# A change to a kernel

A Trainium2 kernel in raw Bass for eight cores. Each change is traced through the code before it is run; then its result is given, and at the end why.

## The inputs

From the reference program:

~~~python
D_MODEL = 1024
BATCH = 2
SEQ = 16384
DEPTH = 2
DEC_BATCH = 8
DEC_SEQ = 16
PAST_LEN = 1024
CHUNK = 64
WINDOW = 128
N_WIN_CHUNKS = WINDOW // CHUNK
HEAD_DIM = 64
N_Q_HEADS = 8
N_KV_HEADS = 2
GROUP = N_Q_HEADS // N_KV_HEADS
ATTN_WIDTH = N_Q_HEADS * HEAD_DIM
KV_WIDTH = N_KV_HEADS * HEAD_DIM
POOL_WINDOWS = (2, 4, 8, 16)
N_POOL_GROUPS = 4
POOL_WIDTH = 512
POOL_GROUP_DIM = POOL_WIDTH // N_POOL_GROUPS
POOL_MAXW = max(POOL_WINDOWS)
POOL_HIST = POOL_MAXW - 1
N_BRANCHES = 2
IN_WIDTH = ATTN_WIDTH + 2 * KV_WIDTH + POOL_WIDTH + N_BRANCHES * D_MODEL
D_FF = 2816
CONV_WIDTH = 3
CONV_HIST = CONV_WIDTH - 1
EPS = 1e-6
NEG_INF = -1e30
kernel_name = "hybrid_streaming_swa_pool_convffn_step"
def setup_inputs(seed: int = 0) -> dict:
    key = jax.random.key(seed)
    ks = jax.random.split(key, 24)
    def nrm(k, shape, scale):
        return jax.random.normal(k, shape, jnp.float32) * scale
    return {
        'x_prompt': nrm(ks[0], (BATCH, SEQ, D_MODEL), 1.0),
        'x_sample': nrm(ks[1], (DEC_BATCH, DEC_SEQ, D_MODEL), 1.0),
        'cache_k': nrm(ks[2], (DEPTH, DEC_BATCH, WINDOW, N_KV_HEADS, HEAD_DIM), 1.0),
        'cache_v': nrm(ks[3], (DEPTH, DEC_BATCH, WINDOW, N_KV_HEADS, HEAD_DIM), 1.0),
        'state_pool': nrm(ks[4], (DEPTH, DEC_BATCH, POOL_HIST, POOL_WIDTH), 1.0),
        'state_conv': nrm(ks[5], (DEPTH, DEC_BATCH, CONV_HIST, 2 * D_FF), 1.0),
        'norm_mix': 1.0 + nrm(ks[6], (DEPTH, D_MODEL), 0.05),
        'w_in': nrm(ks[7], (DEPTH, D_MODEL, IN_WIDTH), D_MODEL ** -0.5),
        'q_norm': 1.0 + nrm(ks[8], (DEPTH, HEAD_DIM), 0.05),
        'k_norm': 1.0 + nrm(ks[9], (DEPTH, HEAD_DIM), 0.05),
        'sinks': nrm(ks[10], (DEPTH, N_Q_HEADS), 1.0),
        'w_pool': nrm(ks[11], (DEPTH, N_POOL_GROUPS, POOL_GROUP_DIM, POOL_GROUP_DIM), POOL_GROUP_DIM ** -0.5),
        'pool_scale': 1.0 + nrm(ks[12], (DEPTH, POOL_WIDTH), 0.05),
        'w_br_attn': nrm(ks[13], (DEPTH, ATTN_WIDTH, D_MODEL), ATTN_WIDTH ** -0.5),
        'w_br_pool': nrm(ks[14], (DEPTH, POOL_WIDTH, D_MODEL), POOL_WIDTH ** -0.5),
        'gate_bias': nrm(ks[15], (DEPTH, N_BRANCHES, D_MODEL), 0.01),
        'w_out': nrm(ks[16], (DEPTH, D_MODEL, D_MODEL), D_MODEL ** -0.5),
        'norm_ffn': 1.0 + nrm(ks[17], (DEPTH, D_MODEL), 0.05),
        'w_up': nrm(ks[18], (DEPTH, D_MODEL, 2 * D_FF), D_MODEL ** -0.5),
        'conv_w': nrm(ks[19], (DEPTH, CONV_WIDTH, 2 * D_FF), CONV_WIDTH ** -0.5),
        'conv_b': nrm(ks[20], (DEPTH, 2 * D_FF), 0.01),
        'w_down': nrm(ks[21], (DEPTH, D_FF, D_MODEL), D_FF ** -0.5),
    }
~~~

## The kernel

This version passes the check below. Parts that the changes do not touch are left out, as marked.

~~~python
from contextlib import ExitStack
import numpy as np
import concourse.bass as bass
import concourse.mybir as mybir
from concourse.bass_utils import run_bass_kernel_spmd
F32 = mybir.dt.float32
BF16 = mybir.dt.bfloat16
ACTF = mybir.ActivationFunctionType
ALU = mybir.AluOpType
NCORES = 8
D = 1024
OWN_TILES = 32
# ... lines 13 to 29 left out
OFF_G = {"n1": 0, "nk": 0, "n2": 8}
# ... lines 31 to 34 left out
UNITS = (["kv", "pin", "q", "ya"] + [f"g{i}" for i in range(4)] + ["out0", "out1"] + [f"up{f}" for f in range(11)]
         + [f"dn{m}" for m in range(8)] + ["wb"])
UIDX = {u: i for i, u in enumerate(UNITS)}
NU = len(UNITS)
def usize(u):
    return 2048 if u == "kv" else 2816 if u[:2] == "dn" else UEL
# ... lines 41 to 71 left out
class Waits:
# ... lines 73 to 75 left out
    def wait_ge(self, sem, value):
        if value > self.seen.get(sem.num, 0):
            self.seen[sem.num] = value
            self.e.wait_ge(sem, value)
# ... lines 80 to 84 left out
def make_items():
    items = []
    for l in range(2):
# ... lines 88 to 99 left out
        for gi, tiles in enumerate(takes):
            it = len(items)
            lead = gi == 0
            c = 0
            for i, t in enumerate(tiles):
                t.update(ti=i, col=c, l=l, it=it, lead=lead)
                c += t["n"]
            c0 = TS if lead else 0
            items.append(dict(tiles=tiles, it=it, l=l, lead=lead, final=(gi == len(takes) - 1), N=c, c0=c0, p0=p0, np=c - c0,
                              b=it % 2, hid="s" if lead else "p",
                              segs=[(0, TS, "s"), (TS, c, "p")] if lead else [(0, c, "p")],
                              own0=(HALO_TILES * 128 - p0 + c0) if lead else None,
# ... lines 112 to 114 left out
def build_nc():
# ... lines 116 to 148 left out
    with es:
# ... lines 150 to 237 left out
        wscaled = ev("wscaled")
        events = [v for b in range(2) for v in x_in[b] + x_out[b]] + w_in + w_cast + w_back + w_dram + [
            xs_in, xk_in, xs_out, wp_in, c_bones, c_cache, c_pv, c_hv, c_bias, c_hist, st_k, st_v, st_p, st_c, st_cp,
            c_mem, c_hv64, a_tab, squared, summed, rooted, normed, ksquared, krooted, knormed, headsq, headrs, part_v,
            state_a, carried, laid, biased, recip, pooled_s, pooled, gated, mixed, conv_a, conv_v, histed, edged, gelud,
            acted, acted_v, edge_c, added, wscaled]
        items = make_items()
        NI = len(items)
        def pvc(l, off, n=1):
            return pv[:, l * PVL + off: l * PVL + off + n]
# ... lines 248 to 263 stand in the diff
            RELEASE += a_r + c_r + wb_ + d_
        NS = len(STREAM)
        SLOT = {}
        for i, un in enumerate(STREAM):
            SLOT[un] = i if i < NSLOT else SLOT[RELEASE[i - NSLOT]]
        SPOS = {un: i for i, un in enumerate(STREAM)}
        def from_input(un):
            it, u = un
            return u == "wb" or (items[it]["l"] == 0 and it <= UIDX[u] % 3)
        def written_back(un):
            it, u = un
            return u != "wb" and items[it]["l"] == 0 and it == UIDX[u] % 3
        def unit(w, it, u):
            s = SLOT[(it, u)]
            if from_input((it, u)):
                w.wait_ge(w_cast[s].sem, w_cast[s].at(it, u))
            else:
                w.wait_ge(w_in[s].sem, w_in[s].at(it, u))
            return wslot[s]
        def final_job(it, u):
# ... lines 284 to 290 stand in the diff
                return it, "y", 0, 7
            if u == "wb":
                return it, "yb", 3, 1
            if u[0] == "g":
                return it, "g", 0, 2 * int(u[1]) + 1
            if u[:3] == "out":
                return it, "out", 4 * int(u[3]) + 3
            if u[:2] == "up":
                return it, "up", 2 * int(u[2:]) + 1, 1
            return it, "down", int(u[2:])
        def heads_of(g):
            return (["kk"] if g["lead"] else []) + ["k", "q0", "q1", "q2", "q3"]
# ... lines 303 to 311 left out
        for g in items:
            if nxt(g):
                for m in range(8):
                    SQN[(g["it"] + 1, "n1", m)] = len(SQN)
            for m in range(8):
                SQN[(g["it"], "n2", m)] = len(SQN)
        SQAT = {v: k for k, v in SQN.items()}
        NORMS = []
        for g in items:
            if nxt(g):
                NORMS.append((g["it"] + 1, "n1"))
            NORMS.append((g["it"], "n2"))
        def parts_of(t):
# ... lines 325 to 329 left out
            if t["kind"] == "m":
                nh = t["nh"]
                return [dict(o=0, n=TS, nk=TS, qo=0, prev=(kcache[l][:], Vcache[l][:]), cur=own(ti, 0, TS), op=one, oc=one),
                        dict(o=TS, n=nh, nk=128, qo=128 - nh, prev=car[0], cur=car[1], op=hv, oc=hv)]
            if ti == 0:
                prev = car[0]
            elif t["lead"] and ti == 1:
                prev = car[1]
            else:
                prev = own(ti - 1, col - 128, 128)
            hp = t["halo"] or t["first"]
            return [dict(o=0, n=n, nk=n, qo=0, prev=prev, cur=own(ti, col, n), op=hv if hp else one, oc=hv if t["halo"] else one)]
# ... lines 342 to 345 left out
        def pin_pieces(g):
            if g["lead"]:
                return [(0, TS, 16), (TS, g["N"], 32 + TS)]
            return [(0, g["N"], 16)]
        def pin_width(g):
            return g["N"] + (32 if g["lead"] else 16)
        def pe(e):
# ... lines 353 to 366 left out
            def norm_sum_direct(it):
                N = items[it]["N"]
                b = begin(it, "n1")
                for m in range(8):
                    w.wait_ge(squared.sem, squared.at(it, "n1", m))
# ... lines 372 to 381 left out
            def head_ones():
                if pend:
                    n = pend.pop()
                    it, j = HEADAT[n]
                    N = head_cols(n)
                    b = begin(it, "ones", j)
                    w.wait_ge(headsq.sem, headsq.at(n))
                    w.wait_ge(c_bones.sem, c_bones.at(0))
                    e.matmul(out=psb[b][:, 0:N], lhsT=bones[:, :], rhs=hsq[n % 2][:, 0:N], start=True, stop=True).then_inc(P.full[b], 1)
            def head(g, j):
                it, N, xb = g["it"], g["N"], xn[g["b"]]
                ws = unit(w, it, "q" if j[0] == "q" else "kv")
# ... lines 394 to 398 left out
                for k in range(8):
# ... lines 400 to 403 left out
                    else:
                        w.wait_ge(normed.sem, normed.at(it, "n1", k))
                        ins = e.matmul(out=psb[b][:, 0:N], lhsT=wv[:, k, c:c + 128], rhs=xb[:, k, 0:N], start=(k == 0), stop=(k == 7))
                ins.then_inc(P.full[b], 1)
                head_ones()
                pend.append(HEADN[(it, j)])
            def value(g, t):
                it, n = g["it"], t["n"]
                wv = unit(w, it, "kv")[:, 0:2048].rearrange("p (k c) -> p k c", k=8)
                b = begin(it, "v", t["ti"])
                for k in range(8):
                    w.wait_ge(normed.sem, normed.at(it, "n1", k))
                    ins = e.matmul(out=psb[b][0:n, 0:128], lhsT=xn[g["b"]][:, k, t["col"]:t["col"] + n], rhs=wv[:, k, 128:256],
                                   start=(k == 0), stop=(k == 7))
                ins.then_inc(P.full[b], 1)
            def key_value(g, i):
                it = g["it"]
                kb, kc = g["kx"]
                wv = unit(w, it, "kv")[:, 0:2048].rearrange("p (k c) -> p k c", k=8)
# ... lines 423 to 427 left out
            def pin(g, c):
                it, N = g["it"], g["N"]
                wv = unit(w, it, "pin")[:].rearrange("p (k c) -> p k c", k=8)
                b = begin(it, "pin", c)
                for k in range(8):
                    w.wait_ge(normed.sem, normed.at(it, "n1", k))
                    ins = e.matmul(out=psb[b][:, 0:N], lhsT=wv[:, k, c * 128:c * 128 + 128], rhs=xn[g["b"]][:, k, 0:N], start=(k == 0), stop=(k == 7))
                ins.then_inc(P.full[b], 1)
            def key_pin(g):
                it = g["it"]
                kb, kc = g["kx"]
                h0 = kc + 256 - HB[g["l"]] - 16
                wv = unit(w, it, "pin")[:].rearrange("p (k c) -> p k c", k=8)
                b = begin(it, "kpin")
                for c in range(4):
                    for k in range(8):
                        ins = e.matmul(out=psb[b][:, c * 16:c * 16 + 16], lhsT=wv[:, k, c * 128:c * 128 + 128], rhs=xn[kb][:, k, h0:h0 + 16],
                                       start=(k == 0), stop=(k == 7))
                ins.then_inc(P.full[b], 1)
            def branch_map(g):
                it = g["it"]
                wb = unit(w, it, "wb")[:].rearrange("p (g c) -> p g c", g=4)
                w.wait_ge(wscaled.sem, wscaled.at(it))
                for q in range(4):
                    for h in range(2):
                        b = begin(it, "yb", q, h)
                        e.matmul(out=psb[b][:, 0:512], lhsT=wps[:, q, :], rhs=wb[:, q, h * 512:h * 512 + 512], start=True,
                                 stop=True).then_inc(P.full[b], 1)
            def project(g, prev):
                it, tl = g["it"], g["tiles"]
                if g["lead"]:
# ... lines 459 to 474 stand in the diff
                if g["lead"] and prev:
                    branch_map(g)
            def scores(g, ti):
                if ti >= len(g["tiles"]):
                    return
                it, t = g["it"], g["tiles"][ti]
                for j in heads_of(g):
                    taken(it, j)
                w.wait_ge(carried.sem, carried.at(it - 1, "k"))
                w.wait_ge(c_cache.sem, c_cache.at(0))
                for si, s in enumerate(parts_of(t)):
                    n = s["n"]
                    cs = slice(t["col"] + s["o"], t["col"] + s["o"] + n)
                    for X in range(2):
                        kx = s["prev"][0] if X == 0 else s["cur"][0]
# ... lines 490 to 495 left out
            def dens(g, ti):
                if ti >= len(g["tiles"]):
                    return
                it, t = g["it"], g["tiles"][ti]
                b = begin(it, "den", ti)
                w.wait_ge(c_mem.sem, c_mem.at("one"))
                w.wait_ge(c_hv64.sem, c_hv64.at(0))
                dv = psb[b][:].rearrange("p (h q) -> p h q", h=4)
                for si, s in enumerate(parts_of(t)):
                    oo = slice(s["o"], s["o"] + s["n"])
                    for X in range(2):
                        lt = s["op"] if X == 0 else s["oc"]
                        nk = 128 if X == 0 else s["nk"]
                        w.wait_ge(biased.sem, biased.at(it, ti, si, X))
                        for h in range(2):
                            ins = e.matmul(out=dv[64 * h:64 * h + 64, :, oo], lhsT=lt[0:nk, :], rhs=PT[ti % NPTB][0:nk, X, h, :, oo],
                                           start=(X == 0), stop=(X == 1))
                ins.then_inc(P.full[b], 1)
            def outs(g, ti):
                if ti >= len(g["tiles"]):
                    return
                it, t = g["it"], g["tiles"][ti]
# ... lines 518 to 521 left out
                if g["lead"]:
# ... lines 523 to 526 left out
                for s in parts_of(t):
                    oo = slice(s["o"], s["o"] + s["n"])
                    for X in range(2):
                        lt = s["prev"][1] if X == 0 else s["cur"][1]
# ... lines 531 to 536 left out
            def down(g, m):
                it, N = g["it"], g["N"]
                wd = unit(w, it, f"dn{m}")[:, 0:2816].rearrange("p (k c) -> p k c", k=22)
                b = begin(it, "down", m)
                for k in range(22):
                    w.wait_ge(acted.sem, acted.at(it, k))
                    w.wait_ge(acted_v.sem, acted_v.at(it, k))
                    ins = e.matmul(out=psb[b][:, 0:N], lhsT=wd[:, k, :], rhs=actT[:, k, 0:N], start=(k == 0), stop=(k == 21))
                ins.then_inc(P.full[b], 1)
            def attend_first(g):
                scores(g, 0)
                scores(g, 1)
                branch_map(g)
                dens(g, 0)
                scores(g, 2)
                dens(g, 1)
                outs(g, 0)
                scores(g, 3)
                dens(g, 2)
                outs(g, 1)
                dens(g, 3)
# ... lines 558 to 582 stand in the diff
                for m in range(8):
                    wg = unit(w, it, f"g{m // 2}")[:].rearrange("p (k c) -> p k c", k=8)
                    for br in (1, 0):
                        o = (m % 2) * 128 + (256 if br == 0 else 0)
                        b = begin(it, "g", br, m)
                        for k in range(8):
                            ins = e.matmul(out=psb[b][:, 0:N], lhsT=wg[:, k, o:o + 128], rhs=xb[:, k, 0:N], start=(k == 0), stop=(k == 7))
                        ins.then_inc(P.full[b], 1)
                        b = begin(it, "y", br, m)
                        if br:
                            w.wait_ge(pooled.sem, pooled.at(it))
# ... lines 594 to 603 left out
                                ins = e.matmul(out=psb[b][:, 0:N], lhsT=wy[:, k, m * 128:m * 128 + 128], rhs=aT[:, k, 0:N], start=(k == 0), stop=(k == 3))
                        ins.then_inc(P.full[b], 1)
            def out_part(g, m, b, k0, k1):
                it, N = g["it"], g["N"]
                wo = unit(w, it, f"out{m // 4}")[:].rearrange("p (k c) -> p k c", k=8)
                o = (m % 4) * 128
                for k in range(k0, k1):
                    w.wait_ge(mixed.sem, mixed.at(it, k))
                    ins = e.matmul(out=psb[b][:, 0:N], lhsT=wo[:, k, o:o + 128], rhs=mixT[:, k, 0:N], start=(k == 0), stop=(k == 7))
                if k1 == 8:
                    ins.then_inc(P.full[b], 1)
# ... lines 615 to 630 stand in the diff
            def up(g):
                it, N, xb = g["it"], g["N"], xn[g["b"]]
                for j in range(22):
                    wu = unit(w, it, f"up{j // 2}")[:].rearrange("p (k c) -> p k c", k=8)
                    for half in range(2):
                        o = half * 256 + (j % 2) * 128
                        b = begin(it, "up", j, half)
                        for k in range(8):
                            w.wait_ge(normed.sem, normed.at(it, "n2", k))
                            ins = e.matmul(out=psb[b][:, 0:N], lhsT=wu[:, k, o:o + 128], rhs=xb[:, k, 0:N], start=(k == 0), stop=(k == 7))
# ... lines 641 to 645 left out
            for g in items:
# ... lines 647 to 654 left out
                else:
                    for m in range(8):
                        down(g, m)
        def act(e):
# ... lines 659 to 661 left out
            def square(it, ni, m):
# ... lines 663 to 665 left out
                if g["lead"]:
                    w.wait_ge(xs_in.sem, xs_in.at(it))
                if ni == "n2":
# ... lines 669 to 675 left out
            def square_direct(it, m):
# ... lines 677 to 679 left out
                e.activation(out=mixT[:, m, 0:g["N"]], in_=x[g["b"]][:, m, 0:g["N"]], func=ACTF.Square).then_inc(squared.tick(it, "n1", m), 1)
            def root(it, ni):
# ... lines 682 to 685 left out
                pit, pni = NORMS[NORMS.index((it, ni)) - 1] if (it, ni) in NORMS[1:] else (0, "n1")
# ... lines 687 to 701 left out
            def head_root():
                if pend:
                    n = pend.pop()
                    it, j = HEADAT[n]
                    N = head_cols(n)
                    b, u = P.of(it, "ones", j)
                    w.wait_ge(P.full[b], u)
                    if n >= 2:
                        pb, pu = P.of(*HEADAT[n - 2])
                        w.wait_ge(P.free[pb], pu)
                    if j in ("kk", "k") and items[it]["lead"]:
                        w.wait_ge(knormed.sem, knormed.at(it, 7))
                    e.activation(out=srt[n % 2][:, 0:N], in_=psb[b][:, 0:N], func=ACTF.Ln, bias=epst[:, 0:1], scale=1.0).then_inc(P.free[b], 1)
                    w.wait_ge(P.free[b], u)
                    e.activation(out=srt[n % 2][:, 0:N], in_=srt[n % 2][:, 0:N], func=ACTF.Exp, scale=-0.5).then_inc(headrs.tick(n), 1)
            def head(g, j):
                n = HEADN[(g["it"], j)]
                N = head_cols(n)
                b, u = P.of(g["it"], j)
                w.wait_ge(P.full[b], u)
                e.activation(out=hsq[n % 2][:, 0:N], in_=psb[b][:, 0:N], func=ACTF.Square).then_inc(headsq.tick(n), 1)
                head_root()
                pend.append(n)
            def value(g, t):
                it, l, n, ti = g["it"], g["l"], t["n"], t["ti"]
                b, u = P.of(it, "v", ti)
                w.wait_ge(P.full[b], u)
                w.wait_ge(carried.sem, carried.at(it - 1, "v"))
                if is_state(t):
                    h = "s" if t["kind"] == "m" else "p"
                    w.wait_ge(st_v.sem, st_v.at(*state_before(t)))
                    e.activation(out=v32[0:n, :], in_=psb[b][0:n, 0:128], func=ACTF.Copy).then_inc(state_a.tick(it, "v", h), 1)
                e.activation(out=Vw[0:n, ti, :], in_=psb[b][0:n, 0:128], func=ACTF.Copy).then_inc(P.free[b], 1)
# ... lines 735 to 739 left out
            def pin_state(g, c):
                it, l, N = g["it"], g["l"], g["N"]
                for t in g["tiles"]:
                    if is_state(t):
                        h = "s" if t["kind"] == "m" else "p"
                        b, u = P.of(it, "pin", c)
                        w.wait_ge(P.full[b], u)
                        w.wait_ge(st_p.sem, st_p.at(*state_before(t)))
                        c0 = 0 if h == "s" else N - 16
                        e.activation(out=p32[:, c, :], in_=psb[b][:, c0:c0 + 16], func=ACTF.Copy).then_inc(state_a.tick(it, "pin", c), 1)
            def branch_map(g):
                it = g["it"]
                for q in range(4):
                    for h in range(2):
                        b, u = P.of(it, "yb", q, h)
                        w.wait_ge(P.full[b], u)
                        e.activation(out=ybf[:, q, h * 512:h * 512 + 512], in_=psb[b][:, 0:512], func=ACTF.Copy).then_inc(P.free[b], 1)
            def project(g, prev):
                it, tl = g["it"], g["tiles"]
                if g["lead"]:
# ... lines 760 to 774 stand in the diff
                if g["lead"] and prev:
                    branch_map(g)
            def probs(g, ti):
                if ti >= len(g["tiles"]):
                    return
                it, t = g["it"], g["tiles"][ti]
                for si, s in enumerate(parts_of(t)):
                    n = s["n"]
                    oo = slice(s["o"], s["o"] + n)
                    for X in range(2):
                        nk = 128 if X == 0 else s["nk"]
                        for h in range(2):
                            b, u = P.of(it, "sc", ti, si, X, h)
# ... lines 788 to 792 left out
            def recips(g, ti):
                if ti >= len(g["tiles"]):
                    return
                it, n = g["it"], g["tiles"][ti]["n"]
                rv = rden[ti][:, 0:4 * n]
                b, u = P.of(it, "den", ti)
                w.wait_ge(P.free[b], u)
                e.activation(out=rv, in_=rv, func=ACTF.Ln).then_inc(recip.tick(it, ti, "ln"), 1)
                w.wait_ge(recip.sem, recip.at(it, ti, "ln"))
                e.activation(out=rv, in_=rv, func=ACTF.Exp, scale=-1.0).then_inc(recip.tick(it, ti, "ex"), 1)
            def attend_first(g):
                probs(g, 0)
                probs(g, 1)
                branch_map(g)
                probs(g, 2)
                recips(g, 0)
                recips(g, 1)
                probs(g, 3)
                recips(g, 2)
                recips(g, 3)
# ... lines 813 to 820 stand in the diff
                recips(g, 3)
            def gates(g, n):
                it, l, N = g["it"], g["l"], g["N"]
                todo = [(n["it"], "n1", m) for m in range(8)] if n else []
                for m in range(8):
                    ub = m % NGV
                    w.wait_ge(pooled.sem, pooled.at(it))
                    w.wait_ge(mixed.sem, mixed.at(it, m - NGV))
                    for br in (1, 0):
                        b, u = P.of(it, "g", br, m)
# ... lines 831 to 837 left out
            def out_squares(g, n):
                it = g["it"]
                if n:
                    root(n["it"], "n1")
                for m in range(4):
                    square(it, "n2", m)
                if n and n["lead"]:
                    key_root(n["it"])
                for m in range(4, 8):
                    square(it, "n2", m)
                if not n:
                    root(it, "n2")
# ... lines 850 to 877 left out
            root(0, "n1")
# ... lines 879 to 899 left out
        def dve(e):
# ... lines 901 to 915 left out
            def norm(g, ni, m):
                it, l, N, b = g["it"], g["l"], g["N"], g["b"]
                w.wait_ge(rooted.sem, rooted.at(it, ni))
                w.wait_ge(c_pv.sem, c_pv.at(0))
                w.wait_ge(x_in[b][m].sem, x_in[b][m].at(it))
                if ni == "n2":
                    ob, ou = P.of(it, "out", m)
                    w.wait_ge(P.free[ob], ou)
                e.scalar_tensor_tensor(out=xn[b][:, m, 0:N], in0=x[b][:, m, 0:N], scalar=pvc(l, OFF_G[ni] + m, 1), in1=rstd[:, 0:N],
                                       op0=ALU.mult, op1=ALU.mult).then_inc(normed.tick(it, ni, m), 1)
# ... lines 926 to 933 left out
            def head(g, j):
# ... lines 935 to 957 left out
            def pin(g, c):
                it = g["it"]
                b, u = P.of(it, "pin", c)
                w.wait_ge(P.full[b], u)
                w.wait_ge(carried.sem, carried.at(it - 1, "pin"))
                w.wait_ge(pooled.sem, pooled.at(it - 1))
                w.wait_ge(state_a.sem, state_a.at(it, "pin", c))
                pieces = pin_pieces(g)
                for i, (a, z, d) in enumerate(pieces):
                    ins = e.tensor_copy(out=pinT[:, c, d:d + z - a], in_=psb[b][:, a:z])
                    ins.then_inc(P.free[b] if i == len(pieces) - 1 else part_v.tick(it, "pin", c), 1)
            def key_pin(g):
                b, u = P.of(g["it"], "kpin")
                w.wait_ge(P.full[b], u)
                w.wait_ge(pooled.sem, pooled.at(g["it"] - 1))
                e.tensor_copy(out=pinT[:, :, 32:48], in_=psb[b][:, 0:64].rearrange("p (c t) -> p c t", c=4)).then_inc(P.free[b], 1)
            def pool_means(g):
                it, N = g["it"], g["N"]
                w.wait_ge(pooled_s.sem, pooled_s.at(it))
                if g["lead"]:
                    w.wait_ge(c_hv.sem, c_hv.at(0))
                    w.wait_ge(wscaled.sem, wscaled.at(it))
                for q in range(4):
                    b, u = P.of(it, "pin", q)
                    w.wait_ge(P.free[b], u)
                    for (a, z, d) in pin_pieces(g):
                        cuts = [(a, z)]
                        if g["lead"] and a > 0:
# ... lines 986 to 1000 left out
                it, t = g["it"], g["tiles"][ti]
# ... lines 1002 to 1012 left out
            def den(g, ti):
                if ti >= len(g["tiles"]):
                    return
                it, n, l = g["it"], g["tiles"][ti]["n"], g["l"]
                b, u = P.of(it, "den", ti)
                w.wait_ge(P.full[b], u)
                w.wait_ge(a_tab.sem, a_tab.at("sink", l))
                e.tensor_tensor(out=rden[ti][:, 0:4 * n].rearrange("p (h q) -> p h q", h=4),
                                in0=psb[b][:].rearrange("p (h q) -> p h q", h=4)[:, :, 0:n],
                                in1=esink[:, l * 4:l * 4 + 4].unsqueeze(2).to_broadcast([128, 4, n]), op=ALU.add).then_inc(P.free[b], 1)
            def attended(g, ti):
                if ti >= len(g["tiles"]):
                    return
                it, t = g["it"], g["tiles"][ti]
                n = t["n"]
                b, u = P.of(it, "ao", ti)
                w.wait_ge(P.full[b], u)
                w.wait_ge(recip.sem, recip.at(it, ti, "ex"))
                e.tensor_tensor(out=aT[:, :, t["col"]:t["col"] + n], in0=psb[b][:].rearrange("p (h q) -> p h q", h=4)[:, :, 0:n],
                                in1=rden[ti][:, 0:4 * n].rearrange("p (h q) -> p h q", h=4), op=ALU.mult).then_inc(P.free[b], 1)
# ... lines 1033 to 1043 left out
                    for br in (1, 0):
                        b, u = P.of(it, "y", br, m)
                        w.wait_ge(P.free[b], u)
                    e.tensor_tensor(out=mixT[:, m, 0:N], in0=gv[:, 2 * ub, 0:N], in1=gv[:, 2 * ub + 1, 0:N], op=ALU.add).then_inc(mixed.tick(it, m), 1)
            def out_add(g, m):
                it, N, xb = g["it"], g["N"], g["b"]
                b, u = P.of(it, "out", m)
                w.wait_ge(P.full[b], u)
                w.wait_ge(normed.sem, normed.at(it, "n1", m))
                v = x[xb][:, m, 0:N]
                e.tensor_tensor(out=v, in0=psb[b][:, 0:N], in1=v, op=ALU.add).then_inc(P.free[b], 1)
# ... lines 1055 to 1096 stand in the diff
                den(g, 0)
                pool_means(g)
                bias(g, 2)
                den(g, 1)
                attended(g, 0)
                bias(g, 3)
                den(g, 2)
                attended(g, 1)
                den(g, 3)
                attended(g, 2)
                attended(g, 3)
# ... lines 1108 to 1126 left out
            def down_add(g, m):
                it, N, xb = g["it"], g["N"], g["b"]
                b, u = P.of(it, "down", m)
                w.wait_ge(P.full[b], u)
                w.wait_ge(normed.sem, normed.at(it, "n2", m))
                if g["lead"]:
                    f = g["own0"]
                    v = x[xb][:, m, 0:TS]
                    e.tensor_tensor(out=v, in0=psb[b][:, 0:TS], in1=v, op=ALU.add).then_inc(part_v.tick(it, "down", m, 0), 1)
                    v = x[xb][:, m, TS:f]
                    e.scalar_tensor_tensor(out=v, in0=psb[b][:, TS:f], scalar=hvt[:, 0:1], in1=v, op0=ALU.mult,
                                           op1=ALU.add).then_inc(part_v.tick(it, "down", m, 1), 1)
                    v = x[xb][:, m, f:N]
                    e.tensor_tensor(out=v, in0=psb[b][:, f:N], in1=v, op=ALU.add).then_inc(P.free[b], 1)
                else:
# ... lines 1142 to 1167 stand in the diff
            key_squares(0)
            key_norm(items[0])
            for m in range(8):
                norm(items[0], "n1", m)
            project(items[0], None)
            attend_first(items[0])
            for g in items:
                n = nxt(g)
                gates(g)
                out_added(g, n)
# ... lines 1178 to 1182 left out
                else:
                    for m in range(8):
                        down_add(g, m)
# ... lines 1186 to 1215 left out
        CASTS = [(u, p) for u in UNITS if u != "wb" for p in range(4)]
        RPOS = {un: i for i, un in enumerate(RELEASE)}
        def pool(e):
# ... lines 1219 to 1231 left out
            def after(it, u):
                cast_load(e, w, RPOS[(it, u)] + NSLOT)
# ... lines 1234 to 1254 left out
            def pool_sums(g, prev):
                it, W = g["it"], pin_width(g)
                if prev:
                    w.wait_ge(acted_v.sem, acted_v.at(prev["it"], 21))
                    w.wait_ge(acted.sem, acted.at(prev["it"], 19))
                for c in range(4):
                    b, u = P.of(it, "pin", c)
                    w.wait_ge(P.free[b], u)
                if g["lead"]:
                    b, u = P.of(it, "kpin")
                    w.wait_ge(P.free[b], u)
                    w.wait_ge(laid.sem, laid.at(it))
                else:
                    w.wait_ge(carried.sem, carried.at(it - 1, "pin"))
# ... lines 1269 to 1275 left out
            def carry(g):
                if g["final"]:
                    return
                it, t, W = g["it"], g["tiles"][-1], pin_width(g)
                ti, c = t["ti"], t["col"]
                w.wait_ge(pooled_s.sem, pooled_s.at(it, 2))
                e.tensor_copy(out=pinT[:, :, 0:16], in_=pinT[:, :, W - 16:W]).then_inc(carried.tick(it, "pin"), 1)
# ... lines 1283 to 1293 left out
            def edges(g):
# ... lines 1295 to 1299 left out
                w.wait_ge(summed.sem, summed.at(it, "n2", 7))
# ... lines 1301 to 1309 left out
            def convolve(g):
# ... lines 1311 to 1317 left out
                for j in range(22):
# ... lines 1319 to 1326 left out
                    if j % 2:
                        f = j // 2
                        casts(g, 1 if f % 2 else 2)
                        after(it, f"up{f}")
            e.memset(epst[:], EPS).then_inc(c_mem.tick("eps"), 1)
            e.memset(ones[:], 1.0 / D).then_inc(c_mem.tick("ones"), 1)
            cast_load(e, w, 0)
            e.dma_start(out=bones[:], in_=bones_d).then_inc(c_bones.tick(0), 16)
            cast_load(e, w, 1)
            cast_load(e, w, 2)
            e.memset(one64[:], 1.0).then_inc(c_mem.tick("one"), 1)
            for l in range(2):
                e.dma_start(out=kcache[l][:], in_=ckT_d[l]).then_inc(c_cache.tick(1), 16)
                e.dma_start(out=Vcache[l][:], in_=cv_d[l]).then_inc(c_cache.tick(2), 16)
                e.dma_start(out=pinhist[l][:], in_=sph_d[l].rearrange("p (c t) -> p c t", c=4)).then_inc(c_cache.tick(0), 16)
# ... lines 1342 to 1349 stand in the diff
            carry(items[0])
            for g in items:
                it, n = g["it"], nxt(g)
                todo = [(n["it"], "n1", m) for m in range(8)] if n else []
                for m in range(8):
                    for _ in range(0 if m < 3 else 1 if m == 3 else 2):
                        if todo:
                            add_square(*todo.pop(0))
                    if m % 2 == 0:
                        casts(g)
                    elif m < 7:
                        after(it, f"g{m // 2}")
                for u in ("g3", "ya"):
                    after(it, u)
                for m in range(4):
                    add_square(it, "n2", m)
                after(it, "out0")
                for m in range(4, 8):
                    add_square(it, "n2", m)
                after(it, "out1")
# ... lines 1370 to 1376 stand in the diff
                edges(g)
                convolve(g)
                if n:
                    if g["l"] == 0 and n["l"] == 1:
                        casts(g, len(CASTS))
                    pool_sums(n, g)
                    for m in range(4):
                        after(it, f"dn{m}")
                    carry(n)
                    for m in range(4, 8):
                        after(it, f"dn{m}")
        def sp(e):
# ... lines 1389 to 1391 left out
            def after(it, u):
                write_back(e, w, it, u)
                plain_load(e, w, RPOS[(it, u)] + NSLOT)
# ... lines 1395 to 1429 left out
            def store(g, m):
                it, b, l, c0, N, p0 = g["it"], g["b"], g["l"], g["c0"], g["N"], g["p0"]
                db, du = P.of(it, "down", m)
# ... lines 1433 to 1436 left out
                else:
                    f = g["own0"] if g["lead"] else 0
                    o = p0 + f - c0 - HALO_TILES * 128
                    e.dma_start(out=yT_o[rows, o:o + N - f], in_=x[b][:, m, f:N]).then_inc(x_out[b][m].tick(it), 16)
            def store_samples(g):
                l, b = g["l"], g["b"]
                for m in range(8):
                    db, du = P.of(g["it"], "down", m)
# ... lines 1445 to 1447 left out
            def states_out(g):
                it, l = g["it"], g["l"]
                for t in g["tiles"]:
                    if is_state(t):
                        h = "s" if t["kind"] == "m" else "p"
                        w.wait_ge(state_a.sem, state_a.at(it, "pin", 3))
# ... lines 1454 to 1468 left out
                        e.dma_start(out=(cs_o if h == "s" else co_o)[l], in_=hist[(h, l)][:]).then_inc(st_c.tick(it, h), 16)
            load_keys(items[0])
            e.dma_start(out=pv[:], in_=pvec).then_inc(c_pv.tick(0), 16)
            e.dma_start(out=hvt[:], in_=hv_d).then_inc(c_hv.tick(1), 16)
            e.dma_start(out=cfix[:], in_=cfix_d).then_inc(c_hv.tick(0), 16)
            load_samples(items[0])
            for m in range(8):
                load(items[0], m)
            pool_matrix(items[0])
            for X, src in enumerate((biasA_d, biasB_d)):
# ... lines 1479 to 1485 stand in the diff
                load(items[1], m)
            for g in items:
                it, n = g["it"], nxt(g)
                if n and n["lead"]:
                    load_keys(n)
                for u in ("g0", "g1", "g2", "g3", "ya"):
                    after(it, u)
                if n and n["lead"]:
                    pool_matrix(n)
# ... lines 1495 to 1501 stand in the diff
                    states_out(n)
                if it == 2:
                    for l in range(2):
                        e.dma_start(out=vs_o[l, 0:128 - TS, :], in_=cv_d[l, TS:128]).then_inc(st_cp.tick("v", l), 16)
                        e.dma_start(out=kcp_o[l], in_=cktm_d[l, TS:128, :]).then_inc(st_cp.tick("k", l), 16)
                for f in range(11):
                    after(it, f"up{f}")
                conv_out(g)
                far = items[it + 2] if it + 2 < NI else None
                for m in range(8):
                    store(g, m)
                    after(it, f"dn{m}")
                    if far and m > 1 and not g["lead"]:
                        load(far, m - 2)
                if g["lead"]:
                    store_samples(g)
                    w.wait_ge(xs_out.sem, xs_out.at(g["l"]))
                if far:
                    for m in range(0 if g["lead"] else 6, 8):
                        load(far, m)
                    if far["lead"]:
# ... lines 1523 to 1551 left out
def _pack_units(w_in, w_pool, w_br_attn, w_br_pool, w_out, w_up, w_down):
    out = np.zeros((2 * NU, 128, UEL), np.float32)
    for l in range(2):
        wi = w_in[l]
        for u, i in UIDX.items():
            if u == "kv":
                a = _fm(wi[:, 512:768], 8)
            elif u == "pin":
# ... lines 1560 to 1564 left out
            elif u == "wb":
# ... lines 1566 to 1676 left out
~~~

## The check

Each version is built for the chip and then run in the instruction-level simulator with its race detector on. The run must end, and the outputs must be finite and agree with the reference within bounds. A version can fail by a data race, a semaphore race, a deadlock, NaN or inf, wrong values, a read of memory that it has not written, or a refusal by the build. The simulator fills memory that was never written with NaN and refuses most reads of bytes that still belong to an earlier tile.

## Change 1, to the kernel above

~~~diff
--- before.py
+++ after.py
@@ -248,16 +248,16 @@
         def nxt(g):
             return items[g["it"] + 1] if g["it"] + 1 < NI else None
         STREAM, RELEASE = [], []
-        for u in ("kv", "pin", "q", "wb"):
+        for u in ("kv", "q", "pin", "wb"):
             STREAM.append((0, u))
-        for u in ("pin", "q", "kv", "wb"):
+        for u in ("q", "pin", "kv", "wb"):
             RELEASE.append((0, u))
         for g in items:
             it, n = g["it"], nxt(g)
             a_s = [(it, u) for u in ("ya", "g0", "g1", "g2", "g3", "out0", "out1")]
             a_r = [(it, u) for u in ("g0", "g1", "g2", "g3", "ya", "out0", "out1")]
-            c_s = [(it + 1, u) for u in (("kv", "pin", "q") if n and n["lead"] else ("pin", "kv", "q"))] if n else []
-            c_r = [(it + 1, u) for u in ("pin", "q", "kv")] if n else []
+            c_s = [(it + 1, u) for u in ("kv", "q", "pin")] if n else []
+            c_r = [(it + 1, u) for u in ("q", "pin", "kv")] if n else []
             wb_ = [(it + 1, "wb")] if n and n["lead"] else []
             d_ = [(it, f"up{f}") for f in range(11)] + [(it, f"dn{m}") for m in range(8)]
             STREAM += a_s + c_s + wb_ + d_
@@ -284,7 +284,7 @@
             if u == "kv":
                 return it, "v", len(items[it]["tiles"]) - 1
             if u == "pin":
-                return it, "pin", 3
+                return (it, "kpin") if items[it]["lead"] else (it, "pin", 3)
             if u == "q":
                 return it, "q3"
             if u == "ya":
@@ -459,16 +459,19 @@
                     head(g, "kk")
                     key_value(g, 0)
                     key_value(g, 1)
-                    head_ones()
-                    key_pin(g)
+                head(g, "k")
+                head(g, "q0")
                 pin(g, 0)
-                pin(g, 1)
-                pin(g, 2)
+                head(g, "q1")
                 if prev:
                     norm_sum(prev["it"], "n2")
+                pin(g, 1)
+                head(g, "q2")
+                pin(g, 2)
+                head(g, "q3")
                 pin(g, 3)
-                for j in ("k", "q0", "q1", "q2", "q3"):
-                    head(g, j)
+                if g["lead"]:
+                    key_pin(g)
                 for t in tl:
                     value(g, t)
                 head_ones()
@@ -558,25 +561,25 @@
                 outs(g, 2)
                 outs(g, 3)
             def down_attend(g, n):
+                down(g, 0)
                 scores(n, 0)
+                down(g, 1)
                 scores(n, 1)
-                down(g, 0)
+                down(g, 2)
+                dens(n, 0)
                 scores(n, 2)
-                down(g, 1)
-                dens(n, 0)
-                down(g, 2)
+                down(g, 3)
                 outs(n, 0)
                 dens(n, 1)
                 scores(n, 3)
-                down(g, 3)
+                down(g, 4)
                 outs(n, 1)
                 dens(n, 2)
-                down(g, 4)
+                down(g, 5)
                 outs(n, 2)
                 dens(n, 3)
-                down(g, 5)
+                down(g, 6)
                 outs(n, 3)
-                down(g, 6)
                 down(g, 7)
             def gates(g):
                 it, N, xb = g["it"], g["N"], xn[g["b"]]
@@ -615,16 +618,16 @@
             def out_proj(g, n):
                 it = g["it"]
                 bs = []
-                for m in range(3):
+                for m in range(2):
                     bs.append(begin(it, "out", m))
                     out_part(g, m, bs[m], 0, 7)
                 if n:
                     norm_sum(n["it"], "n1")
-                for m in range(3):
+                for m in range(2):
                     out_part(g, m, bs[m], 7, 8)
                 if n and n["lead"]:
                     key_norm_sum(n["it"])
-                for m in range(3, 8):
+                for m in range(2, 8):
                     out_part(g, m, begin(it, "out", m), 0, 8)
                 if not n:
                     norm_sum(it, "n2")
@@ -760,15 +763,17 @@
                     head(g, "kk")
                     key_value(g, 0)
                     key_value(g, 1)
-                    head_root()
+                head(g, "k")
+                head(g, "q0")
                 pin_state(g, 0)
-                pin_state(g, 1)
-                pin_state(g, 2)
+                head(g, "q1")
                 if prev:
                     root(prev["it"], "n2")
+                pin_state(g, 1)
+                head(g, "q2")
+                pin_state(g, 2)
+                head(g, "q3")
                 pin_state(g, 3)
-                for j in ("k", "q0", "q1", "q2", "q3"):
-                    head(g, j)
                 for t in tl:
                     value(g, t)
                 head_root()
@@ -813,8 +818,8 @@
             def attend(g):
                 probs(g, 0)
                 probs(g, 1)
+                recips(g, 0)
                 probs(g, 2)
-                recips(g, 0)
                 recips(g, 1)
                 probs(g, 3)
                 recips(g, 2)
@@ -1055,42 +1060,45 @@
             def out_added(g, n):
                 if n and n["lead"]:
                     key_squares(n["it"])
-                for m in range(3):
-                    out_add(g, m)
-                for m in range(3, 6):
+                out_add(g, 0)
+                out_add(g, 1)
+                for m in range(2, 5):
                     if n:
-                        norm(n, "n1", 2 * m - 6)
-                        norm(n, "n1", 2 * m - 5)
+                        norm(n, "n1", 2 * m - 4)
+                        norm(n, "n1", 2 * m - 3)
                     out_add(g, m)
                 if n:
                     norm(n, "n1", 6)
                     norm(n, "n1", 7)
-                out_add(g, 6)
-                out_add(g, 7)
+                for m in range(5, 8):
+                    out_add(g, m)
                 if n and n["lead"]:
                     key_norm(n)
                 if not n:
                     for m in range(8):
                         norm(g, "n2", m)
             def project(g, prev):
+                def rest(a, z):
+                    if prev:
+                        for m in range(a, z):
+                            norm(prev, "n2", m)
                 if g["lead"]:
                     pool_weights(g)
                     head(g, "kk")
+                pin(g, 0)
+                head(g, "k")
+                pin(g, 1)
+                rest(0, 3)
+                head(g, "q0")
+                rest(3, 5)
+                pin(g, 2)
+                head(g, "q1")
+                rest(5, 8)
+                pin(g, 3)
+                head(g, "q2")
+                if g["lead"]:
                     key_pin(g)
-                for c in range(4):
-                    pin(g, c)
-                if prev:
-                    for m in range(5):
-                        norm(prev, "n2", m)
-                head(g, "k")
-                if prev:
-                    norm(prev, "n2", 5)
-                    norm(prev, "n2", 6)
-                head(g, "q0")
-                if prev:
-                    norm(prev, "n2", 7)
-                for j in ("q1", "q2", "q3"):
-                    head(g, j)
+                head(g, "q3")
             def attend_first(g):
                 bias(g, 0)
                 bias(g, 1)
@@ -1142,26 +1150,26 @@
                     v = x[xb][:, m, 0:N]
                     e.tensor_tensor(out=v, in0=psb[b][:, 0:N], in1=v, op=ALU.add).then_inc(P.free[b], 1)
             def down_attended(g, n):
+                down_add(g, 0)
                 bias(n, 0)
+                down_add(g, 1)
                 bias(n, 1)
-                down_add(g, 0)
+                down_add(g, 2)
+                den(n, 0)
                 bias(n, 2)
-                down_add(g, 1)
-                den(n, 0)
-                down_add(g, 2)
+                down_add(g, 3)
                 attended(n, 0)
                 den(n, 1)
                 bias(n, 3)
-                down_add(g, 3)
+                down_add(g, 4)
                 attended(n, 1)
                 den(n, 2)
-                down_add(g, 4)
+                down_add(g, 5)
                 attended(n, 2)
                 den(n, 3)
-                down_add(g, 5)
-                attended(n, 3)
                 pool_means(n)
                 down_add(g, 6)
+                attended(n, 3)
                 down_add(g, 7)
             w.wait_ge(c_hv.sem, c_hv.at(0))
             e.tensor_copy(out=hv64[:], in_=hvt[:, 0:1].to_broadcast([128, 64])).then_inc(c_hv64.tick(0), 1)
@@ -1342,8 +1350,8 @@
             for i in range(3, NSLOT):
                 cast_load(e, w, i)
             pool_history(items[0])
-            for u in ("pin", "q"):
-                after(0, u)
+            after(0, "q")
+            after(0, "pin")
             pool_sums(items[0], None)
             for u in ("kv", "wb"):
                 after(0, u)
@@ -1370,7 +1378,7 @@
                 if n:
                     if n["lead"]:
                         pool_history(n)
-                    for u in ("pin", "q", "kv"):
+                    for u in ("q", "pin", "kv"):
                         after(n["it"], u)
                     if n["lead"]:
                         after(n["it"], "wb")
@@ -1479,7 +1487,7 @@
                 e.dma_start(out=actF[:, X * 1024:(X + 1) * 1024], in_=src.rearrange("p h q -> p (h q)")).then_inc(c_bias.tick(X), 16)
             for l in range(2):
                 e.dma_start(out=hist[("s", l)][:], in_=scT_d[l]).then_inc(c_hist.tick(l), 16)
-            for u in ("pin", "q", "kv", "wb"):
+            for u in ("q", "pin", "kv", "wb"):
                 after(0, u)
             states_out(items[0])
             for m in range(8):
@@ -1495,7 +1503,7 @@
                 after(it, "out0")
                 after(it, "out1")
                 if n:
-                    for u in ("pin", "q", "kv"):
+                    for u in ("q", "pin", "kv"):
                         after(n["it"], u)
                     if n["lead"]:
                         after(n["it"], "wb")
~~~

### Trace

1. Hunks in order.
   - STREAM/RELEASE swap `pin` and `q` (weight slots).
   - `final_job` maps a lead `pin` to `kpin`.
   - PE `project` interleaves heads and pins, and moves `key_pin` last.
   - PE `down_attend` puts `down(g, 0)` first.
   - `out_proj` holds 2 partial banks, formerly 3.
   - ACT `project` interleaves alike. ACT `attend` moves `recips(g, 0)` before `probs(g, 2)`.
   - DVE `out_added`, `project` and `down_attended` are reordered.
   - The Pool and SP release loops become `q`, `pin`, `kv`.
   - No shape, operand or tensor is new.

2. Weight ring. `SLOT[un] = i if i < NSLOT else SLOT[RELEASE[i - NSLOT]]` pairs the two lists by position. Item 0 streams kv, q, pin, wb and releases q, pin, kv, wb. PE's last uses in a lead come as q3, pin 3, `kpin`, values, then `branch_map`, so the release order follows PE order. Pool runs `after(0, "q")`, `after(0, "pin")`, and later kv and wb. SP runs the same four. In the loop both use `("q", "pin", "kv")`, as `c_r` does. All copies agree.

3. Could a slot be reloaded under `key_pin`? It reads `unit(w, it, "pin")` after `pin(g, 3)`. The old final job would now be too early, but `return (it, "kpin") if items[it]["lead"] else (it, "pin", 3)` names the new last reader. PE matmuls complete in program order per the Trainium skill's TensorE page, so kpin's full count also covers pin 3. For kv, `key_value` and kk precede the values, so `("v", last)` still covers every use. For q, q3 is still last.

4. Lead `project`, PE bank demands in order: kk, kv0, kv1, k, ones-kk, q0, ones-k, pin0, q1, ones-q0, sum-n2, pin1, q2, ones-q1, pin2, q3, ones-q2, pin3, kpin, values, ones-q3. The allocator is left out. Assuming a ring of eight:
   - q1 reuses kk's bank. DVE `head(kk)` needs kk's root, which ACT does in `head(g, "k")`, and ones-kk is already issued.
   - pin1 reuses k's bank. DVE reaches `head(k)` after `pin(g, 0)`, which needs `state_a` pin 0. ACT gives that after `head(q0)`, and PE has issued all of it.
   - ones-q1 reuses q0's bank. DVE reaches `head(q0)` after pin1 and `rest(0, 3)`. `rest` needs root n2, which ACT does after `head(q1)`. sum-n2 and pin1 are issued earlier.
   - ones-q2 reuses q1's bank, behind `rest(3, 5)` and pin2, both supplied.
   - The second value reuses q2's bank, behind pin3, which is issued.
   There is no cycle.

5. The same for a non-lead item: k, q0, ones-k, pin0, q1, ones-q0, sum, pin1, then q2 on k's bank, ones-q1 on q0's, pin2, q3, ones-q2 on q1's, pin3, v0, v1, and v2 on q2's. Each freeing DVE step waits on earlier PE jobs and on ACT steps already fed. No cycle appears here either.

6. ACT `head_root` waits for DVE's head n-2 through `P.free[pb]`. In a lead, root q0 (inside `head(q1)`) waits for kk. Root q1 (inside `head(q2)`) waits for DVE `head(k)`, behind pin0, whose `pin_state(g, 0)` came earlier on ACT. Root q2 (inside `head(q3)`) waits for DVE `head(q0)`, behind pin1 and `rest(0, 3)`; `pin_state(g, 1)` and `root(prev, "n2")` both precede `head(q2)` on ACT. The last root, q3, waits for DVE `head(q1)`, behind pin2 and `pin_state(g, 2)`, again earlier. `hsq[n % 2]` is rewritten only after the root of n-2 saw its ones matmul full. Every wait points backward.

7. DVE `rest` writes `xn[prev b][:, m, 0:N]` after `rooted`. Which PE reads of that buffer could still be pending? Gates of prev finished before its out jobs, and `norm` waits `P.free[ob]` for n2. The remaining candidate is `key_pin`, which reads `xn[kb][:, k, h0:h0 + 16]`. Before, it stood ahead of `norm_sum(prev["it"], "n2")`, so the root followed it. Now it follows that sum, and no wait orders `rest` behind it. This is a hazard for the layer-1 lead if `kb` is prev's buffer and the columns from `kc` fall below prev's N.

8. What do the printed lines show of `kx`? Its definition is left out, and so are the tile takes. The access is a pair, buffer plus column `kc`, with 256 columns reckoned from `kc` in `h0 = kc + 256 - HB[l] - 16`. A column offset suggests that the keys sit beside an item's columns. A final item of two tiles would leave columns 256 to 511 free. If `kb` is g's own buffer, the region lies outside prev's buffer entirely. The overlap is therefore possible but unshown.

9. pinT and key_pin on DVE. It writes columns 32:48; lead pieces write 16 to 16 + TS and from 32 + TS. With a 16-column sample (`DEC_SEQ`) these are 16:32 and 48 onward, so they are disjoint. Pool's `pool_sums` waits for all pins and for `kpin`, so the late copy is covered.

10. `down_attend` against `down_attended`: PE gives down0, sc0, down1, sc1, down2, den0, sc2, down3, out0, den1, sc3, down4, out1, den2, down5, out2, den3, down6, out3, down7. DVE takes down_add0, bias0, add1, bias1, add2, den0, bias2, add3, attended0, den1, bias3, add4, attended1, den2, add5, attended2, den3, means, add6, attended3, add7. The orders match. `pool_means` waits for Pool's `pooled_s`, which rests on pins and on `acted`, not on down6.

11. ACT `recips(g, 0)` before `probs(g, 2)`: it needs DVE den0, which needs PE `dens(n, 0)`, which needs `biased` of tile 0. PE issues dens0 before scores 2, and DVE runs den0 before bias 2, so probs 2 is not a precondition. `attend_first` keeps its own matching order.

12. `out_proj`: two banks wait at k = 7, then the n1 sum. DVE adds 0 and 1, then norms 0 and 1 of n (m = 2), add 2, on through m = 4 (norms 4, 5), then 6 and 7, then adds 5 to 7. That gives eight norms and eight adds. ACT roots n1 before squaring n2, and PE runs the sum before m = 2. It closes.

13. Weighing. Slots, release jobs, banks and engine orders all close on the printed lines, with the allocator taken as a ring. The riskiest access is `key_pin`'s late read of `xn[kb]` against `rest`'s n2 writes. No printed wait closes it; only the placement of `kx` can, and its definition is left out. If the columns overlapped, the first failure would be a data race on xn in the layer-1 lead. The offset form makes disjoint columns the likelier reading, so the forecast is a pass with real doubt.

Verdict before the run: it passes the check (chance of passing: 62 in 100).

### Result

The version deadlocked.

~~~text
DeadlockException: Deadlock detected!
simulate(): machine quiescent with 5 timeline(s) still parked — deadlock:
  Core 0: ACT waits for PE, PE waits for ACT.
  Core 0: ACT is stuck at I-21344 (EventSemaphore, just before kernel.py:717): full0 (Sem100) is 3 and must be >= 4. PE I-287 (Matmult, kernel.py:390) would add 1, but comes 2 instructions after I-285, where PE is stuck; 303 more instructions would add to it.
  Core 0: PE is stuck at I-285 (EventSemaphore, just before kernel.py:390): free0 (Sem108) is 2 and must be >= 3. ACT I-21346 (Activation, kernel.py:717) would add 1, but comes 2 instructions after I-21344, where ACT is stuck; 304 more instructions would add to it.
  Core 0: PL is stuck at I-36320 (EventSemaphore, just before kernel.py:1206): full4 (Sem104) is 3 and must be >= 6. PE I-296 (Matmult, kernel.py:497) would add 1, but comes 11 instructions after I-285, where PE is stuck; 302 more instructions would add to it.
  Core 0: DVE is stuck at I-28307 (EventSemaphore, just before kernel.py:961): headrs (Sem196) is 5 and must be >= 6. ACT I-21348 (Activation, kernel.py:719) would add 1, but comes 4 instructions after I-21344, where ACT is stuck; 86 more instructions would add to it.
  Core 0: SP is stuck at I-39818 (EventSemaphore, just before kernel.py:1218): full3 (Sem103) is 3 and must be >= 10. PE I-294 (Matmult, kernel.py:497) would add 1, but comes 9 instructions after I-285, where PE is stuck; 302 more instructions would add to it.
~~~

## Trying a fix

PE is stuck at line 390, the ones matmul of `head_ones`, needing free0 at 3; ACT at line 717, the `Ln` of `head_root`, needs that matmul's full0 of 4. DVE waits for headrs 6, the sixth root, q3. Counting item 0 with two norm sums first, eight banks in a ring and four value tiles (likely, as those lines are left out), q3 is job 16, followed by ones-q2, `pin(g, 3)`, `key_pin(g)` and four values. Ones-q3 is job 24, on q3's own bank 0. DVE frees that bank only after root q3, which needs ones-q3. Moving pin 3 and `key_pin` behind `head(g, "q3")` stretched the distance from six jobs to eight. Ones-q3 must come earlier, with ACT's root in step. Placing both before the values serves every item whatever its tile count.

~~~diff
--- before.py
+++ after.py
@@ -473,7 +473,7 @@
                 if g["lead"]:
                     key_pin(g)
+                head_ones()
                 for t in tl:
                     value(g, t)
-                head_ones()
                 if g["lead"] and prev:
                     branch_map(g)
@@ -775,7 +775,7 @@
                 head(g, "q3")
                 pin_state(g, 3)
+                head_root()
                 for t in tl:
                     value(g, t)
-                head_root()
                 if g["lead"] and prev:
                     branch_map(g)
~~~

Ones-q3 now comes four jobs after q3 in a lead and three in other items. The fourth value of a lead takes q3's bank, but by then PE has issued ones-q3 and ACT has rooted it before any value. Root q3 waits for DVE `head(g, "q1")`, behind pin 2, already fed. The deadlock could have hidden a race of the late `key_pin` read of `xn[kb]` with `rest`, since the placement of `kx` is left out. Chance of passing: 72 in 100.

The patched version passed the check.

The run confirms that issuing ones-q3 and its root before the values breaks the cycle; no chip ran the patched version. It cures the fault and keeps the new interleaving of heads and pins; only the values no longer stand between q3 and its ones matmul. "Ones-q3 must come earlier" is too strong: `key_pin` ahead of `head(g, "q3")` also shortens the distance (not run). The job numbers rest partly on left-out lines, but the message fits them: full0 stands at 3 and ones-q3 would be the fourth job on bank 0.

## Why change 1 failed

A job on a rotating ring of banks waits until the bank's previous user is freed, so this release may depend neither on that job itself nor on anything queued behind it. The rule is read from the message, since `begin` is left out. Before the change, pin 3 and kpin preceded the heads, so only ones-q2 and four values stood between q3 and ones-q3. A chip would hang too (not run): the Trainium skill's page on debugging hangs lists unsatisfiable semaphore waits.

The trace in hindsight. Step 4 went wrong. It listed "pin3, kpin, values, ones-q3" and stopped at "The second value reuses q2's bank". It never placed the last job. Four values, as the `scores(g, 3)` and `dens(g, 3)` calls suggest, put ones-q3 on q3's bank. Setting `head_ones()` after the loop `for t in tl:` beside DVE's need for q3's root would have shown the cycle.

The step also mixed in sum-n2, which item 0 lacks because `project(items[0], None)` passes no `prev`; with four values the tail distance is eight either way. Step 5's non-lead order is safe: without kpin, and with four values, ones-q3 comes seven jobs after q3 and lands on pin 2's bank. Step 6 checked the last root only against `head(q1)`, not against the bank that its ones matmul needs, so "Every wait points backward" was too broad. Step 13's claim that banks close fails with them.

The `key_pin` race suspected in steps 7 and 8 concerns an order that the patched version keeps, and its check reported none.

To carry over. When jobs on a rotating bank ring are reordered, count from each job that holds its bank to the job its release depends on, through the tail and with the largest tile count. A distance equal to the ring size or larger is a deadlock.
